# Router logits computed token-major into one PSUM bank, with the score transpose removed

A Trainium2 kernel in raw Bass, reviewed for correctness before it was run.

## The reference

~~~python
import math
import jax, jax.numpy as jnp
from jax import lax
import numpy as np
D_MODEL = 1024
BATCH = 1
SEQ = 1024
DEPTH = 2
CHUNK = 64
N_MIXERS = 2
N_SB_LAYERS = (DEPTH + 1) // 2
N_CV_LAYERS = DEPTH // 2
SB_HEADS = 16
SB_HEAD_DIM = D_MODEL // SB_HEADS
Q_BLOCK = 128
CONV_WIDTH = 31
N_EXPERTS = 16
N_GROUPS = 4
EXPERTS_PER_GROUP = N_EXPERTS // N_GROUPS
TOP_K = 2
D_EXPERT = 512
EXPERT_BLOCK = 256
NORM_EPS = 1e-6
kernel_name = "hybrid_stickbreak_conformer_groupmoe"
def rms_norm(x, g):
    xf = x.astype(jnp.float32)
    y = xf * lax.rsqrt(jnp.mean(xf * xf, axis=-1, keepdims=True) + NORM_EPS)
    return (y * g.astype(jnp.float32)).astype(x.dtype)
def layer_norm(x, g, b):
    xf = x.astype(jnp.float32)
    mu = jnp.mean(xf, axis=-1, keepdims=True)
    var = jnp.mean(jnp.square(xf - mu), axis=-1, keepdims=True)
    y = (xf - mu) * lax.rsqrt(var + NORM_EPS) * g.astype(jnp.float32) + b.astype(jnp.float32)
    return y.astype(x.dtype)
def modulate(h, shift, scale):
    return h * (1 + scale[:, None, :]) + shift[:, None, :]
def stick_breaking_attention(q, k, v):
    S = q.shape[2]
    inv_sqrt_d = 1.0 / math.sqrt(q.shape[-1])
    outs = []
    for qb in range(S // Q_BLOCK):
        q0, q1 = qb * Q_BLOCK, (qb + 1) * Q_BLOCK
        qi = q[:, :, q0:q1]
        kj = k[:, :, :q1]
        vj = v[:, :, :q1]
        z = jnp.einsum('bhqd,bhkd->bhqk', qi, kj).astype(jnp.float32) * inv_sqrt_d
        t_idx = q0 + jnp.arange(Q_BLOCK)[:, None]
        s_idx = jnp.arange(q1)[None, :]
        mask = s_idx < t_idx
        log_beta = jax.nn.log_sigmoid(z)
        log_1m_beta = jnp.where(mask, jax.nn.log_sigmoid(-z), 0.0)
        acc = lax.cumsum(log_1m_beta, axis=3, reverse=True) - log_1m_beta
        a = jnp.where(mask, jnp.exp(log_beta + acc), 0.0)
        outs.append(jnp.einsum('bhqk,bhkd->bhqd', a.astype(v.dtype), vj))
    return jnp.concatenate(outs, axis=2)
def stick_breaking_mixer(h, w_qkv, w_o):
    B, S, D = h.shape
    qkv = (h @ w_qkv).reshape(B, S, 3, SB_HEADS, SB_HEAD_DIM)
    q = qkv[:, :, 0].transpose(0, 2, 1, 3)
    k = qkv[:, :, 1].transpose(0, 2, 1, 3)
    v = qkv[:, :, 2].transpose(0, 2, 1, 3)
    o = stick_breaking_attention(q, k, v).transpose(0, 2, 1, 3).reshape(B, S, D)
    return o @ w_o
def conformer_conv_module(h, w_in, b_in, w_dw, b_dw, ln_g, ln_b, w_out, b_out):
    D = h.shape[-1]
    u = h @ w_in + b_in
    u = u[..., :D] * jax.nn.sigmoid(u[..., D:])
    u = lax.conv_general_dilated(
        u, w_dw[:, None, :].astype(u.dtype),
        window_strides=(1,), padding=[(CONV_WIDTH - 1, 0)],
        dimension_numbers=('NWC', 'WIO', 'NWC'), feature_group_count=D) + b_dw
    u = jax.nn.silu(layer_norm(u, ln_g, ln_b))
    return u @ w_out + b_out
def route(hf, w_router, b_router):
    T = hf.shape[0]
    scores = jax.nn.sigmoid((hf @ w_router).astype(jnp.float32))
    sel = scores + b_router.astype(jnp.float32)
    sel_g = sel.reshape(T, N_GROUPS, EXPERTS_PER_GROUP)
    group_score = jnp.sum(lax.top_k(sel_g, TOP_K)[0], axis=-1)
    g = jnp.argmax(group_score, axis=-1)
    in_group = jnp.take_along_axis(sel_g, g[:, None, None], axis=1)[:, 0]
    _, local = lax.top_k(in_group, TOP_K)
    idx = g[:, None] * EXPERTS_PER_GROUP + local
    w = jnp.take_along_axis(scores, idx, axis=1)
    w = w / jnp.sum(w, axis=-1, keepdims=True)
    return idx.astype(jnp.int32), w
def moe_ffn(h, w_router, b_router, w_gate, w_up, w_down):
    B, S, D = h.shape
    T = B * S
    TK = T * TOP_K
    hf = h.reshape(T, D)
    idx, wts = route(hf, w_router, b_router)
    flat_e = idx.reshape(-1)
    flat_tok = jnp.repeat(jnp.arange(T, dtype=jnp.int32), TOP_K)
    flat_w = wts.reshape(-1)
    counts = jax.ops.segment_sum(jnp.ones((TK,), jnp.int32), flat_e, num_segments=N_EXPERTS)
    padded = (counts + EXPERT_BLOCK - 1) // EXPERT_BLOCK * EXPERT_BLOCK
    pad_end = jnp.cumsum(padded)
    pad_start = pad_end - padded
    start = jnp.cumsum(counts) - counts
    order = jnp.argsort(flat_e)
    se = flat_e[order]
    dest = pad_start[se] + (jnp.arange(TK, dtype=jnp.int32) - start[se])
    n_rows = TK + N_EXPERTS * EXPERT_BLOCK
    n_blk = n_rows // EXPERT_BLOCK
    row_tok = jnp.full((n_rows,), T, jnp.int32).at[dest].set(flat_tok[order])
    row_w = jnp.zeros((n_rows,), jnp.float32).at[dest].set(flat_w[order])
    blk_e = jnp.minimum(jnp.searchsorted(pad_end, jnp.arange(n_blk) * EXPERT_BLOCK, side='right'),
                        N_EXPERTS - 1).astype(jnp.int32)
    h_pad = jnp.concatenate([hf, jnp.zeros((1, D), hf.dtype)], axis=0)
    xb = h_pad[row_tok].reshape(n_blk, EXPERT_BLOCK, D)
    def expert_block(args):
        xe, e = args
        return (jax.nn.silu(xe @ w_gate[e]) * (xe @ w_up[e])) @ w_down[e]
    yb = lax.map(expert_block, (xb, blk_e)).reshape(n_rows, D)
    y = jnp.zeros((T + 1, D), yb.dtype).at[row_tok].add(yb * row_w[:, None].astype(yb.dtype))
    return y[:T].reshape(B, S, D)
def setup_inputs(seed: int = 0) -> dict:
    key = jax.random.key(seed)
    ks = jax.random.split(key, 24)
    D, F, E = D_MODEL, D_EXPERT, N_EXPERTS
    nrm = lambda k, shape, s: jax.random.normal(k, shape, jnp.float32) * s
    return {
        "x": nrm(ks[0], (BATCH, SEQ, D), 1.0),
        "c": nrm(ks[1], (BATCH, D), 1.0),
        "norm1_g": 1.0 + nrm(ks[2], (DEPTH, D), 0.02),
        "norm2_g": 1.0 + nrm(ks[3], (DEPTH, D), 0.02),
        "w_ada": nrm(ks[4], (DEPTH, D, 6 * D), 0.5 * D ** -0.5),
        "b_ada": nrm(ks[5], (DEPTH, 6 * D), 0.02),
        "sb_w_qkv": nrm(ks[6], (N_SB_LAYERS, D, 3 * D), D ** -0.5),
        "sb_w_o": nrm(ks[7], (N_SB_LAYERS, D, D), D ** -0.5),
        "cv_w_in": nrm(ks[8], (N_CV_LAYERS, D, 2 * D), D ** -0.5),
        "cv_b_in": nrm(ks[9], (N_CV_LAYERS, 2 * D), 0.02),
        "cv_w_dw": nrm(ks[10], (N_CV_LAYERS, CONV_WIDTH, D), CONV_WIDTH ** -0.5),
        "cv_b_dw": nrm(ks[11], (N_CV_LAYERS, D), 0.02),
        "cv_ln_g": 1.0 + nrm(ks[12], (N_CV_LAYERS, D), 0.02),
        "cv_ln_b": nrm(ks[13], (N_CV_LAYERS, D), 0.02),
        "cv_w_out": nrm(ks[14], (N_CV_LAYERS, D, D), D ** -0.5),
        "cv_b_out": nrm(ks[15], (N_CV_LAYERS, D), 0.02),
        "w_router": nrm(ks[16], (D, E), D ** -0.5),
        "b_router": nrm(ks[17], (E,), 0.01),
        "moe_w_gate": nrm(ks[18], (DEPTH, E, D, F), D ** -0.5),
        "moe_w_up": nrm(ks[19], (DEPTH, E, D, F), D ** -0.5),
        "moe_w_down": nrm(ks[20], (DEPTH, E, F, D), F ** -0.5),
        "final_g": 1.0 + nrm(ks[21], (D,), 0.02),
    }
def reference(x, c, norm1_g, norm2_g, w_ada, b_ada, sb_w_qkv, sb_w_o,
              cv_w_in, cv_b_in, cv_w_dw, cv_b_dw, cv_ln_g, cv_ln_b, cv_w_out, cv_b_out,
              w_router, b_router, moe_w_gate, moe_w_up, moe_w_down, final_g):
    cond = jax.nn.silu(c)
    for layer in range(DEPTH):
        mod = cond @ w_ada[layer] + b_ada[layer]
        sh1, sc1, g1, sh2, sc2, g2 = jnp.split(mod, 6, axis=-1)
        h = modulate(rms_norm(x, norm1_g[layer]), sh1, sc1)
        j = layer // N_MIXERS
        if layer % N_MIXERS == 0:
            y = stick_breaking_mixer(h, sb_w_qkv[j], sb_w_o[j])
        else:
            y = conformer_conv_module(h, cv_w_in[j], cv_b_in[j], cv_w_dw[j], cv_b_dw[j],
                                      cv_ln_g[j], cv_ln_b[j], cv_w_out[j], cv_b_out[j])
        x = x + g1[:, None, :] * y
        h = modulate(rms_norm(x, norm2_g[layer]), sh2, sc2)
        x = x + g2[:, None, :] * moe_ffn(h, w_router, b_router,
                                        moe_w_gate[layer], moe_w_up[layer], moe_w_down[layer])
    return rms_norm(x, final_g)
_drawn_inputs = setup_inputs
def setup_inputs(seed=0):
    import zlib
    import numpy as np
    out = dict(_drawn_inputs(seed))
    spreads = {}
    factors = {'cv_b_in': 4.233,
     'cv_b_dw': 3.283,
     'cv_ln_g': 3.633,
     'cv_ln_b': 4.353,
     'cv_b_out': 3.555,
     'final_g': 2.75}
    for name, (base, spread) in spreads.items():
        noise = np.random.default_rng([zlib.crc32(name.encode()), seed]).standard_normal(out[name].shape)
        drawn = base * np.exp(spread * noise) if base else spread * noise
        out[name] = __import__('jax').numpy.asarray(drawn.astype(out[name].dtype))
    for name, factor in factors.items():
        out[name] = (out[name] * factor).astype(out[name].dtype)
    return out
~~~

## The kernel before

This version passed the check below.

Parts that the change does not touch are left out, as marked.

~~~python
from contextlib import ExitStack
import concourse.bass as bass
from concourse import mybir
P = 128
T, D, F, E = 1024, 1024, 512, 16
HEADS, HD = 16, 64
TT, DC = T // P, D // P
GROUPS, EPG = 4, 4
CW = 31
EPS = 1e-6
PIECE = DC * 512
ADA = 12
FIRST_ADA = 4
REST_ADA = 2 * ADA - FIRST_ADA
ADA_GROUPS = REST_ADA // 4
GROUP_AFTER = (4, 7, 9, 12, 14)
UNIT = 32
QUARTERS = P // UNIT
MINBLK = 2
MAXBLK = 2 * T // UNIT + MINBLK * (E - 2)
TABLE = MAXBLK + 4
PARTS = 4
QUARTER = D // QUARTERS
FIRST = 5
TILES = (FIRST, TT - FIRST)
WIDTH = (P * FIRST, T - P * FIRST)
TAPS = 4
TAP_SETS = 8
SUMMED = [(0, 3), (1, 0), (1, 1), (1, 2), (1, 3)]
VECTOR = [(0, c) for c in (0, 1, 2, 4, 5, 6, 7)] + [(1, c) for c in range(4, DC)]
TURNED = [(0, 0), (0, 1), (0, 2), (0, 4), (0, 3), (0, 5), (0, 6), (0, 7),
          (1, 4), (1, 0), (1, 5), (1, 1), (1, 2), (1, 6), (1, 3), (1, 7)]
GATED_AT = {(0, 19): 1, (1, 6): 2, (1, 25): 3, (2, 12): 4, (2, 30): 5, (3, 27): 6, (4, 15): 7, (4, 26): 8, (5, 6): 9,
            (5, 17): 10, (6, 3): 11, (6, 19): 12, (7, 8): 13, (7, 16): 14, (7, 22): 15}
KEPT_AT = {(0, 7): FIRST + 1, (0, 17): FIRST + 2}
MEASURED_AT, SCALED_AT = (7, 15), (7, 18)
TURNED_AFTER = {2: 0, 4: 1, 6: 2, 7: 3, 8: 4, 10: 5, 12: 6, 14: 7}
SUMMED_AFTER = {5: 0, 10: 1, 11: 2, 12: 3}
def trunk(nc, x, c_col, b_ada, final_g, vec_cols, b_out, b_router, w_router, w_ada, w_qkv, w_o, w_in, w_out,
          w_gate_up, w_down, w_taps, out):
    f32, i32 = mybir.dt.float32, mybir.dt.int32
    ALU, ACT, AX = mybir.AluOpType, mybir.ActivationFunctionType, mybir.AxisListType
    ds = bass.ds
    mod_dram = nc.dram_tensor("mod_rows", (2 * 6 * D,), f32, kind="Internal").ap()
    h_dram = [nc.dram_tensor(f"h_rows{l}", (T, D), f32, kind="Internal").ap() for l in range(2)]
    y_dram = [nc.dram_tensor(f"expert_rows{l}", (MAXBLK * UNIT, D), f32, kind="Internal").ap() for l in range(2)]
    ctx = ExitStack()
    with ctx:
        def sb(name, shape, dt=f32):
            return ctx.enter_context(nc.sbuf_tensor(name, shape, dt))
        def sem(name):
            return ctx.enter_context(nc.semaphore(name))
# ... lines 53 to 89 left out
        vslot = [kv[:, (2 + u) * PIECE:(3 + u) * PIECE] for u in range(2)]
        bias = oT[:, :, :].rearrange("p c t -> p (c t)").rearrange("p (u n) -> p u n", u=2)
        ada_first = [ring[:, 2, :], ring[:, 0, :], ring[:, 1, :], vslot[0]]
        cond_wide = kv[:, 2 * D:2 * D + 32 * DC].rearrange("p (c m) -> p c m", m=32)
# ... lines 94 to 96 left out
        vt = kv[:, 2 * PIECE:4 * PIECE].rearrange("p (s f) -> p s f", s=TT)
        beta, omega, prob = hT[:, 0:2, :], hT[:, 2:4, :], hT[:, 4:6, :]
        probT = [hT[:, 6:8, :], ring[:, 2, D:3 * D].rearrange("p (u t) -> p u t", u=2)]
        oTs = [oT[:, :, :], bcA[:, :].rearrange("p (c t) -> p c t", c=DC)]
        UW = T + CW - 1
        u_all = kv[:, 0:DC * UW].rearrange("p (c t) -> p c t", c=DC)
# ... lines 103 to 107 left out
        usig = kv[:, o_:o_ + 2 * WIDTH[0]].rearrange("p (b t) -> p b t", b=2)
        late_sums = kv[:, o_:o_ + 3 * WIDTH[1]].rearrange("p (b t) -> p b t", t=WIDTH[1])
        pflat = pbuf[:, :, :].rearrange("p b t -> p (b t)")
        tap_sums = [bcB[:, 0:WIDTH[0]], pflat[:, 1648:1648 + WIDTH[1]]] + [late_sums[:, b, :] for b in range(3)]
        w_tap = iota_i[:, :].bitcast(f32)
        fold = maskb[:, :].bitcast(f32)[:, 0:32]
        o_ += 2 * WIDTH[0]
        cv = kv[:, o_:o_ + 2 * WIDTH[0]].rearrange("p (b t) -> p b t", b=2)
        y_new = kv[:, o_:o_ + D]
        scT = oT[:, 0:2, :]
        hflat = hT[:, :, :].rearrange("p c t -> p (c t)")
        xg = [hflat[:, QUARTER * u:QUARTER * (u + 1)] for u in range(2)]
        xs = hflat[:, 768:768 + QUARTER]
        xs_c = xs.rearrange("p (c t) -> p c t", c=DC)
        xT = hflat[:, 512:768].rearrange("p (c t) -> p c t", c=DC)
        sg, ha, haT = hflat[:, 1024:1152], hflat[:, 1152:1280], hflat[:, 1280:1408]
        yo = [hflat[:, 1792 + QUARTER * u:1792 + QUARTER * (u + 1)] for u in range(2)]
        spare = kv[:, 3 * PIECE:4 * PIECE]
        wset = [[ring[:, 0, :], ring[:, 1, :]], [kv[:, 0:PIECE], kv[:, PIECE:2 * PIECE]],
                [hflat[:, DC * P * 4:DC * P * 8], spare]]
        wdown = [[ring[:, 2, D * f:D * (f + 1)] for f in range(QUARTERS)],
                 [kv[:, 2 * PIECE + D * f:2 * PIECE + D * (f + 1)] for f in range(QUARTERS)],
                 [bcA[:, :], bcB[:, :], oT[:, :, :].rearrange("p c t -> p (c t)"), pbuf[:, 0, 0:D]]]
        final_gain = ring[:, 2, 0:D]
        y_upper = [kv[:, D * b:D * (b + 1)] for b in range(4)]
        y_lower = [spare[:, D * t:D * (t + 1)] for t in range(4)] + wdown[2]
        hots = hflat[:, 2304:2304 + TT * (3 * UNIT + TABLE)].bitcast(mybir.dt.bfloat16)
        low_hot, low_row, low_tile = (
            hots[:, 2 * TT * UNIT * k:2 * TT * UNIT * (k + 1)].rearrange("p (n s) -> p n s", s=UNIT) for k in range(3))
        high_hot = hots[:, 6 * TT * UNIT:6 * TT * UNIT + 2 * TT * TABLE].rearrange("p (n b) -> p n b", b=TABLE)
        def tmp(n, w=E):
            return spare[:, n * P:n * P + TT * w].rearrange("p (t e) -> p t e", t=TT)
        route_both, route_run, reset = (
            spare[:, n * P:n * P + E * (TT + 1)].rearrange("p (e t) -> p e t", t=TT + 1) for n in (24, 26, 28))
        ps = ctx.enter_context(nc.psum_tensor("ps", [P, 8 * 512], f32))
        def bank(b, n=1):
# ... lines 144 to 171 left out
            sem("values_done"), sem("gates_done"), sem("usig_done"), sem("u_done"), sem("conv_done"))
        conv_turned, conv_kept, diag_made, taps_summed, taps_kept = (
            sem("conv_turned"), sem("conv_kept"), sem("diag_made"), sem("taps_summed"), sem("taps_kept"))
        ln_root, ln_scaled, bn_made, normed, turned_back, ln_done = (
            sem("ln_root"), sem("ln_scaled"), sem("bn_made"), sem("normed"), sem("turned_back"),
            sem("ln_done"))
        x_biased, shift_loaded = sem("x_biased"), [sem(f"shift_loaded{u}") for u in range(2)]
        out_done, out_kept, out_read, out_used = sem("out_done"), sem("out_kept"), sem("out_read"), sem("out_used")
        both = lambda name: [sem(f"{name}{l}") for l in range(2)]
        scT_made = both("scT_made")
        logits_done, score_done, picked, counted, hot_made = (
            both("logits_done"), both("score_done"), both("picked"), both("counted"), both("hot_made"))
        bounds_made, table_summed, table_made = both("bounds_made"), both("table_summed"), both("table_made")
        w_loaded = [[sem(f"w_loaded{s}{k}") for k in range(3)] for s in range(3)]
        warmed, idx_made, idx_next = sem("warmed"), both("idx_made"), both("idx_next")
        x_gathered = [[sem(f"x_gathered{l}{u}") for u in range(2)] for l in range(2)]
        x_turned, x_scaled, xT_kept = both("x_turned"), both("x_scaled"), both("xT_kept")
        up_done, silu_done, ha_made, haT_kept = both("up_done"), both("silu_done"), both("ha_made"), both("haT_kept")
        down_done, y_kept = both("down_done"), both("y_kept")
        stored = both("stored")
        y_gathered = [sem(f"y_gathered{b}") for b in range(4)]
        x_added, rows_stored = both("x_added"), both("rows_stored")
        y_stored = [[sem(f"y_stored{l}{u}") for u in range(2)] for l in range(2)]
        dve_step, g_loaded = sem("dve_step"), sem("g_loaded")
        final_made, lower_landed = sem("final_made"), [sem(f"lower_landed{b}") for b in range(2)]
        block = ctx.enter_context(nc.Block())
        MOD = [(0, 0, 1, 2), (0, 3, 4, 5), (1, 0, 1, 2), (1, 3, 4, 5), (0, 3, 4, 5), (1, 3, 4, 5)]
# ... lines 199 to 204 left out
        PAIRS = TT * DC
# ... lines 206 to 209 left out
        def z_of(p, u):
            qb = p // DC
            return bank(2 * u + p % 2) if qb < TT // 2 else bank(2 * u, 2)
        def wo_bank(qb, half):
            return bank(7) if qb < TT - 1 else bank(2 + half)
        def turn_bank(n, t):
            if n == 1:
                return 4 * (t % 2)
            return (2, 4, 2, 4, 2, 0, 2, 0)[t] if n == 3 else (0, 2, 0, 2, 4, 2, 4, 2)[t] if n == 0 else 0 if t >= FIRST else 2 * (t % 2)
        def logits_bank(l, half):
            return 4 + half if l else 7 - half
        def turned_there(n, t):
            return max([k for k in range(t) if turn_bank(n, k) == turn_bank(n, t)], default=-1)
        def gates_bank(i):
            return (4, 6, 2)[2 * i % 3]
        def values_bank(i):
            return (4, 6, 2)[(2 * i + 1) % 3]
        def parts(h, b):
            return ps[:, 512 * b:512 * (b + 2 - h)].rearrange("p (b t) -> p b t", t=512)[
                :, :, 0:WIDTH[h] // (2 - h)]
        def first_column(t):
            return P * t if t < 3 else 512 + P * (t - 3)
        FIRST_PARTS = ((0, 3), (3, FIRST))
# ... lines 233 to 238 left out
        def shifted(n, q):
# ... lines 240 to 244 left out
            return (bcA, bcB)[q // 2][:, w * (q % 2):w * (q % 2 + 1)]
        tap_set = oT[:, :, :].rearrange("p c t -> p (c t)")
        def sums_bank(n):
            return (0, 3, 7, 5, 3)[n]
        def reduced_after(cc):
            return sum(cc >= after for after in GROUP_AFTER)
        def mod_row(l, j):
            return mod_dram[(6 * l + j) * D:(6 * l + j + 1) * D].partition_broadcast(P)
# ... lines 253 to 260 left out
        def _(sp):
            sp.dma_start(cols[:, :], vec_cols).then_inc(cols_loaded, 16)
            sp.dma_start(wr[:, :, :], w_router).then_inc(cols_loaded, 16)
            sp.dma_start(brt[:, :], b_router.partition_broadcast(P)).then_inc(cols_loaded, 16)
            def load_x(h):
                tiles = slice(TT // 2 * h, TT // 2 * (h + 1))
# ... lines 267 to 310 left out
            def experts(l):
                if l:
                    sp.wait_ge(score_done[l], 1)
                    first_expert(l, 2, 0)
                    for b in range(4):
# ... lines 316 to 397 left out
        def _(pool):
# ... lines 399 to 467 left out
            for qb in range(TT):
# ... lines 469 to 471 left out
                if qb in (3, 4):
                    if qb == 3:
                        pool.wait_ge(zeros_made, 1)
                    pool.dma_start(y_dram[qb - 3][MINBLK * E * UNIT:, :].rearrange("(b p) d -> p b d", p=P),
                                   ring[:, 2, 0:D].unsqueeze(1).to_broadcast([P, (MAXBLK - MINBLK * E) * UNIT // P, D])).then_inc(
                                       stored[qb - 3], 16)
            after_wait = ln_var
            def moe(l):
                for b in range(4):
                    pool.wait_ge(h_stored[b], 16 * TT // 4 * (l + 1))
                nc.gpsimd.memset(idx_now[:, :], 0).then_inc(idx_made[l], 1)
                pool.wait_ge(score_done[l], 1)
                pool.wait_ge(idx_made[l], 1)
                pool.indirect_dma_start(
# ... lines 486 to 552 left out
        def _(act):
# ... lines 554 to 557 left out
            def square(n, t):
                if n == 1:
                    spare_row = ring[:, 2, 3 * D:4 * D] if t < TT - 1 else bcB[:, :]
                else:
                    spare_row = oT[:, :, :].rearrange("p c t -> p (c t)")
                nc.scalar.activation(spare_row, xtile(t), ACT.Square,
                                     accum_out=ss[:, t:t + 1]).then_inc(sq_done, 1)
                act.wait_ge(sq_done, TT * n + t + 1)
            def roots(n, t, tiles=1):
                nc.scalar.activation(rstd[:, t:t + tiles], ss[:, t:t + tiles], ACT.Sqrt, bias=eps[:, :],
                                     scale=1.0 / D).then_inc(root_done, tiles)
            def norm_keep(n, t):
                act.wait_ge(h_turned, TT * n + t + 1)
                for c in range(4):
                    ins = nc.scalar.activation(hT[:, c, t * P:(t + 1) * P],
                                               bank(turn_bank(n, t))[:, c * P:(c + 1) * P], ACT.Identity,
                                               bias=modc[:, n, 0, c:c + 1], scale=modc[:, n, 1, c:c + 1])
                ins.then_inc(h_kept, 1)
            def keep_scores(l, half):
                act.wait_ge(logits_done[l], half + 1)
                nc.scalar.activation(scT[:, half, :], bank(logits_bank(l, half))[:, 0:P], ACT.Sigmoid).then_inc(scT_made[l], 1)
            def keep_rows(g):
                if g >= 2:
                    act.wait_ge(row_stored[g % 2], 64 * (g // 2))
                act.wait_ge(ada_reduced, g + 1)
                nc.scalar.activation(ada_out[:, g % 2, :], bank(4 + g % 2), ACT.Copy).then_inc(row_kept, 1)
            act.wait_ge(const_made, 2)
            for h in range(2):
                act.wait_ge(x_loaded[h], 16)
                for t in range(TT // 2 * h, TT // 2 * (h + 1)):
                    square(0, t)
                roots(0, TT // 2 * h, TT // 2)
                for t in range(TT // 2 * h, TT // 2 * (h + 1)):
# ... lines 591 to 593 left out
                    else:
                        act.wait_ge(h_turned, t + 1)
                        nc.scalar.activation(hT[:, 0:4, t * P:(t + 1) * P],
                                             bank(turn_bank(0, t)).rearrange("p (c j) -> p c j", c=4), ACT.Copy
                                             ).then_inc(h_kept, 1)
# ... lines 599 to 662 left out
                    keep_outputs((p - 2) // 4)
                if p >= 19 and (p - 19) % DC == 0:
                    act.wait_ge(x_made, 2 * ((p - 19) // DC) + 2)
                    square(1, (p - 19) // DC)
            act.wait_ge(x_made, 2 * (TT - 1))
            square(1, TT - 2)
            roots(1, TT - 2)
            keep_outputs(2 * TT - 1)
            def moe(l):
                keep_scores(l, 1)
                def silu(b):
                    act.wait_ge(up_done[l], b + 1)
                    nc.scalar.activation(sg, bank(0)[:, 0:P], ACT.Silu).then_inc(silu_done[l], 1)
                def store(b, half):
                    act.wait_ge(y_kept[l], b + 2)
                    for q in range(QUARTERS):
                        act.dma_start(y_dram[l][ds(b * UNIT, UNIT), QUARTER * q:QUARTER * (q + 1)],
                                      yo[half][UNIT * q:UNIT * (q + 1), :]
                                      ).then_inc(y_stored[l][half], 16)
# ... lines 682 to 690 left out
                store(2 * pairs - 1, 1)
                nc.scalar.activation(table_ahead[:, l:l + 1], eps[:, :], ACT.Sqrt)
                for u in range(2):
                    act.wait_ge(x_gathered[l][u], 16 * pairs)
                    act.wait_ge(y_stored[l][u], 16 * QUARTERS * pairs)
                nc.scalar.activation(ss[:, 0:1], eps[:, :], ACT.Copy).then_inc(rows_stored[l], 1)
            act.wait_ge(modc_made, 4)
            for t in range(4):
                norm_keep(1, t)
            act.wait_ge(x_made, 2 * TT)
            square(1, TT - 1)
            roots(1, TT - 1)
            norm_keep(1, 4)
            nc.scalar.activation(table_ahead[:, 3:4], eps[:, :], ACT.Sigmoid)
            norm_keep(1, 5)
            norm_keep(1, 6)
            keep_scores(0, 0)
            norm_keep(1, 7)
            moe(0)
            def gate(i):
                h, c = i // DC, i % DC
                act.wait_ge(gates_done, i + 1)
                if i >= 2:
                    act.wait_ge(u_done, i - 1)
                if i == 0:
                    for t0, t1 in FIRST_PARTS:
                        at = 512 * gates_bank(0) + first_column(t0)
                        ins = nc.scalar.activation(usig[:, 0, P * t0:P * t1], ps[:, at:at + P * (t1 - t0)], ACT.Sigmoid,
                                                   bias=b_in_c[:, 8:9])
                    ins.then_inc(usig_done, 1)
                    return
                nc.scalar.activation(in_parts(h, usig[:, i % 2, 0:WIDTH[h]]), parts(h, gates_bank(i)), ACT.Sigmoid,
                                     bias=b_in_c[:, 8 + c:9 + c]).then_inc(usig_done, 1)
            for t in range(TT + 2):
# ... lines 725 to 770 left out
            def bn_root(g, n):
                act.wait_ge(bn_made, g + n)
                nc.scalar.activation(ln_var[:, g:g + n], bn_all[:, g:g + n, 1], ACT.Sqrt,
                                     bias=eps[:, :]).then_inc(ln_root, n)
            nc.scalar.activation(table_ahead[:, 2:3], eps[:, :], ACT.Sqrt)
            bn_root(0, FIRST)
# ... lines 777 to 799 left out
            for n in range(3, 7):
                keep_out(n)
                keep_chunk(n + 9)
            nc.scalar.activation(table_ahead[:, 2:3], eps[:, :], ACT.Sqrt)
            bn_root(FIRST, TILES[1])
            keep_out(7)
# ... lines 806 to 827 left out
            norm_keep(3, 1)
            norm_keep(3, 2)
            late_square(6)
            roots(3, 6)
            norm_keep(3, 3)
            norm_keep(3, 4)
            late_square(7)
            roots(3, 7)
            norm_keep(3, 5)
            keep_scores(1, 0)
            norm_keep(3, 6)
            norm_keep(3, 7)
            moe(1)
            for t in range(TT):
                act.wait_ge(x_added[1], t + 1)
                square(4, t)
                roots(4, t)
        @block.vector
        def _(dve):
# ... lines 847 to 851 left out
            V = nc.vector
            for n, dst in enumerate((tokid[:, :], pref_g[:, :, :].rearrange("p t g -> p (t g)"),
                                     pref_e[:, :, :].rearrange("p t e -> p (t e)"))):
                dve.wait_ge(const_made, 3 + n)
# ... lines 856 to 908 left out
            for t in range(TT // 2, TT):
                norm_keep(0, t)
            V.memset(oT[:, :, :], 0.0).then_inc(bias_zeroed, 1)
            dve.wait_ge(h_turned, TT)
            def sum_pieces(g, first=False):
# ... lines 914 to 965 left out
            norm_scale(1, 5)
            norm_keep(1, 0)
            norm_scale(1, 6)
            norm_keep(1, 1)
            norm_keep(1, 2)
            add_projection(TT - 1, 0)
            norm_keep(1, 3)
            add_projection(TT - 1, 1)
            def moe(l):
                sc, sel, rank, best = (tmp(n) for n in range(4))
                beats = spare[:, 4 * P:7 * P].rearrange("p (n j s) -> p n j s", j=EPG, s=EPG - 1)
                chosen = spare[:, 7 * P:9 * P].rearrange("p (k t e) -> p k t e", k=2, t=TT)
                gs, same, group = (tmp(n, GROUPS) for n in (10, 11, 12))
                top = tmp(13, 1)
                padded, ends, zero = (spare[:, (16 + n) * P:(16 + n) * P + E] for n in range(3))
                first_row = tmp(19)
                products = spare[:, 20 * P:22 * P].rearrange("p (k t e) -> p k t e", k=2, t=TT)
                def mark(ins):
                    steps[0] += 1
                    ins.then_inc(dve_step, 1)
                    return steps[0]
                def after(count):
                    dve.wait_ge(dve_step, count)
                def grouped(ap):
                    return ap.rearrange("p t (g j) -> p (t g) j", j=EPG)
                V.memset(reset[:, :, 1:], 1.0)
                V.memset(reset[:, :, 0], 0.0)
                V.memset(route_both[:, :, 0], 0.0)
                V.memset(zero, 0.0)
                V.memset(bounds[:, :], 0).then_inc(y_kept[l], 1)
                dve.wait_ge(score_done[l], 1)
                dve.wait_ge(cols_loaded, 48)
                score = bank(6)[:, 0:TT * 32].rearrange("p (t e) -> p t e", t=TT)[:, :, 0:E]
                biased = mark(V.tensor_tensor(sel, score, brt[:, :].unsqueeze(1).to_broadcast([P, TT, E]), ALU.add))
                V.tensor_copy(sc, score)
                after(biased)
                s4 = grouped(sel)
                for d in range(1, EPG):
                    V.tensor_tensor(beats[:, :, 0:EPG - d, d - 1], s4[:, :, 0:EPG - d], s4[:, :, d:EPG], ALU.is_lt)
                    ins = V.tensor_tensor(beats[:, :, d:EPG, EPG - 1 - d], s4[:, :, 0:EPG - d], s4[:, :, d:EPG],
                                          ALU.is_ge)
                step(ins)
                step(V.tensor_reduce(grouped(rank), beats, AX.X, ALU.add))
                step(V.scalar_tensor_tensor(grouped(best), grouped(rank), 2.0, s4, ALU.is_lt, ALU.mult))
                step(V.tensor_reduce(gs.rearrange("p t g -> p (t g)"), grouped(best), AX.X, ALU.add))
                step(V.tensor_reduce(top, gs, AX.X, ALU.max))
                step(V.tensor_tensor(same, gs, top.to_broadcast([P, TT, GROUPS]), ALU.is_equal))
                step(V.tensor_tensor(same, same, pref_g[:, :, :], ALU.mult))
                step(V.tensor_reduce(top, same, AX.X, ALU.max))
                step(V.tensor_tensor(group, same, top.to_broadcast([P, TT, GROUPS]), ALU.is_equal))
                in_group = group.rearrange("p t g -> p (t g)").unsqueeze(2).to_broadcast([P, TT * GROUPS, EPG])
                by_group = "p t (g j) -> p t g j"
                both_picked = mark(V.scalar_tensor_tensor(
                    route_both[:, :, 1:].rearrange("p (g j) t -> p t g j", j=EPG), rank.rearrange(by_group, j=EPG), 2.0,
                    group.unsqueeze(3).to_broadcast([P, TT, GROUPS, EPG]), ALU.is_lt, ALU.mult))
                for k in range(2):
                    V.scalar_tensor_tensor(grouped(chosen[:, k, :, :]), grouped(rank), float(k), in_group, ALU.is_equal,
                                           ALU.mult)
                after(both_picked)
                flat = [ap.rearrange("p e t -> p (e t)") for ap in (route_run, reset, route_both)]
                V.tensor_tensor_scan(flat[0], flat[1], flat[2], 0.0, ALU.mult, ALU.add).then_inc(picked[l], 1)
# ... lines 1027 to 1031 left out
                last, odd = ends[:, E - 1:E], slot_i[:, 0, 0:1]
                started = mark(V.tensor_tensor(padded, ends, padded, ALU.subtract))
                copied = mark(V.tensor_copy(odd, last))
                after(started)
                placed = mark(V.tensor_tensor(first_row, bank(5)[:, 0:P].rearrange("p (t e) -> p t e", t=TT),
                                              padded.unsqueeze(1).to_broadcast([P, TT, E]), ALU.add))
# ... lines 1038 to 1187 left out
            V.memset(u_all[:, :, 0:CW - 1], 0.0)
            V.tensor_reduce(fold, ident[:, :].rearrange("p (j m) -> p m j", j=TAPS), AX.X, ALU.add).then_inc(diag_made, 1)
            def gated(i):
                h, c = i // DC, i % DC
# ... lines 1192 to 1294 left out
            for t in range(TT + 1):
# ... lines 1296 to 1299 left out
                if t:
                    norm_scale(4, t - 1)
        @block.tensor
        def _(pe):
            mm = nc.tensor.matmul
            pe.wait_ge(cond_made, 2)
            def modulation(n):
                if n < 3:
                    pe.wait_ge(at_loaded[(n + 2) % 3], 16)
                for c in range(DC):
                    q = c % QUARTERS
                    if n == 3 and c % 4 == 0:
                        pe.wait_ge(last_loaded[c // 4], 16)
                    ins = mm(bank(4 + n)[32 * q:32 * q + 32, :], cond_wide[:, c, :],
                             ada_first[n][:, 512 * c:512 * c + 512],
                             start=(c < QUARTERS), stop=(c >= QUARTERS), skip_group_check=True)
                ins.then_inc(ada_used, 1)
            def turn_modulation(n):
                pe.wait_ge(ada_row, n + 1)
                for c in range(4 * n, 4 * n + 4):
                    ins = mm(bank(4)[:, c:c + 1], kv[:, c * P:(c + 1) * P], ones[:, 0:1], start=True, stop=True)
                if n == FIRST_ADA - 1:
                    ins.then_inc(row_turned, 1)
            def turn(n, t):
                pe.wait_ge(h_made, TT * n + t + 1)
                if turned_there(n, t) >= 0:
                    turned(n, turned_there(n, t))
                for c in range(DC):
                    ins = nc.tensor.transpose(bank(turn_bank(n, t), 2)[:, c * P:(c + 1) * P],
                                              hrow(n, t)[:, c * P:(c + 1) * P], ident[:, :])
                ins.then_inc(h_turned, 1)
            def turned(n, t):
                pe.wait_ge(h_kept, TT * n + t + 1)
                pe.wait_ge(h_kept2, TT * n + t + 1)
            def logits(n, half):
                tiles = range(TT // 2 * half, TT // 2 * (half + 1))
                for t in tiles:
                    turned(n, t)
                for c in range(DC):
                    for g, t in enumerate(tiles):
                        ins = mm(bank(logits_bank(n // 2, half))[32 * g:32 * g + 32, 0:P], wr[:, c, :], hT[:, c, t * P:(t + 1) * P],
                                 start=(c == 0), stop=(c == DC - 1), skip_group_check=True)
                ins.then_inc(logits_done[n // 2], 1)
            def project_rows(cc, half, chunks):
                j, q = cc // 4, cc % 4
                for c in chunks:
                    if half == 0 and cc == 0:
                        pe.wait_ge(chunk_made, c + 1)
                    ins = mm(bank(qk_bank(cc) + half), ring[:, j % 3, D * q + P * c:D * q + P * c + P],
                             hT[:, c, 512 * half:512 * half + 512], start=(c == 0), stop=(c == DC - 1))
                return ins
            pe.wait_ge(const_made, 2)
# ... lines 1352 to 1371 left out
            project_rows(1, 0, range(DC // 2, DC))
            turned(0, TT - 1)
            reduced = 0
            for cc in range(16):
# ... lines 1376 to 1393 left out
            for t in range(TT):
# ... lines 1395 to 1398 left out
                for half in range(2):
# ... lines 1400 to 1402 left out
                    ins.then_inc(proj_done, 1)
            def scores(p):
                qb, c = p // DC, p % DC
                w = (qb + 1) * P
# ... lines 1407 to 1414 left out
                for u in range(2):
                    mm(z_of(p, u)[:, w - P:w], identb[:, :], maskb[:, :], start=False, stop=True).then_inc(z_done, 1)
            def turn_probabilities(p, u):
                qb, g = p // DC, 2 * p + u
# ... lines 1419 to 1439 left out
            def project(qb, half, chunks):
                for c in chunks:
# ... lines 1442 to 1449 left out
                    if c % 4 == 0:
                        pe.wait_ge(oT_kept, 2 * qb + c // 4 + 1)
                    ins = mm(wo_bank(qb, half), oTs[qb % 2][:, c, :], ring[:, half, 512 * c:512 * c + 512],
                             start=(c == 0), stop=(c == DC - 1))
                    if c == DC - 1:
                        ins.then_inc(wo_done, 1)
            pe.wait_ge(proj_kept, 24)
            for p in range(PAIRS + 2):
                if p < PAIRS:
                    scores(p)
                if 1 <= p <= PAIRS:
                    turn_probabilities(p - 1, 0)
# ... lines 1462 to 1470 left out
            project(TT - 1, 0, range(DC // 2))
            turn(1, 0)
            project(TT - 1, 1, range(DC // 2))
            turn(1, 1)
            turn(1, 2)
            project(TT - 1, 0, range(DC // 2, DC))
            turn(1, 3)
            project(TT - 1, 1, range(DC // 2, DC))
            def moe(l):
                pe.wait_ge(scT_made[l], 2)
                for half in range(2):
                    ins = nc.tensor.transpose(bank(6)[:, P * half:P * half + P], scT[:, half, :], ident[:, :])
                ins.then_inc(score_done[l], 1)
                pe.wait_ge(picked[l], 1)
                mm(bank(5)[:, P:P + E], ones[:, :], route_run[:, :, TT], start=True, stop=True)
                mm(bank(5)[:, 0:P], upper[:, :], route_both[:, :, 1:].rearrange("p e t -> p t e"), start=True, stop=False)
                mm(bank(5)[:, 0:P], ones[:, :], route_run[:, :, 0:TT].rearrange("p e t -> p t e"), start=False,
                   stop=True).then_inc(counted[l], 1)
                def load_ends(experts):
                    return [pe.value_load(bounds[0:1, e + 1:e + 2], min_val=MINBLK * (e + 1), max_val=MAXBLK)
                            for e in experts]
                pe.wait_ge(bounds_made[l], 1)
                ends = load_ends(range(E // 2))
                for k, low in enumerate((low_row, low_tile)):
                    pe.wait_ge(hot_made[l], k + 1)
                    for n in range(2 * TT):
                        for q in range(QUARTERS):
                            ins = mm(bank(6)[UNIT * q:UNIT * (q + 1), 0:TABLE], low[:, n, :], high_hot[:, n, :],
                                     start=(n == 0 and k == 0), stop=(n == 2 * TT - 1 and k == 1),
                                     skip_group_check=True)
                ins.then_inc(table_summed[l], 1)
                ends += load_ends(range(E // 2, E))
                def gate_up(b, s, first_unit=False):
# ... lines 1504 to 1506 left out
                    for c in range(DC):
                        for q in range(QUARTERS):
                            ins = mm(bank(0)[UNIT * q:UNIT * (q + 1), 0:2 * P], xT[:, c, :],
                                     wset[s][q // 2][:, 512 * c + 256 * (q % 2):512 * c + 256 * (q % 2) + 256],
                                     start=(c == 0), stop=(c == DC - 1), skip_group_check=True)
                    ins.then_inc(up_done[l], 1)
                def down(b, s):
                    pe.wait_ge(haT_kept[l], b + 1)
                    pe.wait_ge(y_kept[l], b + 1)
                    for f in range(QUARTERS):
                        for q in range(QUARTERS):
                            ins = mm(bank(6)[UNIT * q:UNIT * (q + 1), 0:QUARTER], haT[:, UNIT * f:UNIT * (f + 1)],
                                     wdown[s][f][:, QUARTER * q:QUARTER * (q + 1)],
                                     start=(f == 0), stop=(f == QUARTERS - 1), skip_group_check=True)
                    ins.then_inc(down_done[l], 1)
                def expert(e):
# ... lines 1523 to 1529 left out
                    with pe.Fori(first + 1, ends[e]) as b:
                        gate_up(b, s)
                        pe.wait_ge(w_loaded[s][2], pieces)
                        down(b - 1, s)
                for e in range(E):
                    expert(e)
                down(ends[-1] - 1, 1)
            turn(1, 4)
            turn(1, 5)
            logits(1, 0)
            turn(1, 6)
            turn(1, 7)
            logits(1, 1)
            moe(0)
            def first_input(t, part):
                pe.wait_ge(cv_loaded[part], 16 * PARTS)
                turned(2, t)
                to = ps[:, 512 * (gates_bank, values_bank)[part](0):][:, first_column(t):first_column(t) + P]
                for k in range(DC):
                    ins = mm(to, ring[:, part, 512 * k:512 * k + P], hT[:, k, t * P:(t + 1) * P],
                             start=(k == 0), stop=(k == DC - 1), skip_group_check=True)
                if t == FIRST - 1:
                    ins.then_inc((gates_done, values_done)[part], 1)
            def gated_input(i, part):
# ... lines 1554 to 1558 left out
                for b in range(2 - h):
                    at = WIDTH[0] * h + w * b
                    for k in range(DC):
                        ins = mm(bank((gates_bank, values_bank)[part](i) + b)[:, 0:w],
                                 ring[:, j % 3, 512 * k + P * (c % 4):512 * k + P * (c % 4) + P],
                                 hT[:, k, at:at + w], start=(k == 0), stop=(k == DC - 1))
                ins.then_inc((gates_done, values_done)[part], 1)
            def turn_chunk(n):
# ... lines 1567 to 1682 left out
            project_out(6, 0)
            turn(3, 1)
            project_out(6, 1)
            turn(3, 2)
            project_out(7, 0)
            turn(3, 3)
            turn(3, 4)
            project_out(7, 1)
            turn(3, 5)
            logits(3, 0)
            turn(3, 6)
            turn(3, 7)
            logits(3, 1)
            moe(1)
def kernel(**inputs):
    import numpy as np
    import concourse.bacc as bacc
    from concourse.bass_utils import run_bass_kernel_spmd
    a = {k: np.asarray(v) for k, v in inputs.items()}
    def pieces(w, k, order=None):
        w = w.reshape(-1, k, P, w.shape[-1] // 512, 512).transpose(0, 3, 2, 1, 4)
        w = w.reshape(-1, P, k * 512)
# ... lines 1705 to 1745 left out
    for name, v in data.items():
        v = np.ascontiguousarray(v)
        arrays[f"in_{name}"] = v
        args.append(nc.dram_tensor(f"in_{name}", v.shape, mybir.dt.from_np(v.dtype), kind="ExternalInput").ap())
    out = nc.dram_tensor("out_x", (T, D), mybir.dt.float32, kind="ExternalOutput").ap()
# ... lines 1751 to 1754 left out
~~~

## The change

The router product is turned around. Each tile of `hT` becomes the stationary operand and `wr[:, c, 0:E]` the moving one, so logits come out with tokens on partitions, 16 columns per tile, all eight tiles in one PSUM bank. One Sigmoid on ScalarE then writes the scores straight to SBUF, which removes the `scT` buffer, the two PE transposes and the `scT_made` semaphores. Logits are issued tile by tile between the last turns, so that little router work is left after the last tile arrives.

~~~diff
--- before.py
+++ after.py
@@ -113,9 +113,8 @@
         fold = maskb[:, :].bitcast(f32)[:, 0:32]
         o_ += 2 * WIDTH[0]
         cv = kv[:, o_:o_ + 2 * WIDTH[0]].rearrange("p (b t) -> p b t", b=2)
         y_new = kv[:, o_:o_ + D]
-        scT = oT[:, 0:2, :]
         hflat = hT[:, :, :].rearrange("p c t -> p (c t)")
         xg = [hflat[:, QUARTER * u:QUARTER * (u + 1)] for u in range(2)]
         xs = hflat[:, 768:768 + QUARTER]
         xs_c = xs.rearrange("p (c t) -> p c t", c=DC)
@@ -177,9 +176,8 @@
             sem("ln_done"))
         x_biased, shift_loaded = sem("x_biased"), [sem(f"shift_loaded{u}") for u in range(2)]
         out_done, out_kept, out_read, out_used = sem("out_done"), sem("out_kept"), sem("out_read"), sem("out_used")
         both = lambda name: [sem(f"{name}{l}") for l in range(2)]
-        scT_made = both("scT_made")
         logits_done, score_done, picked, counted, hot_made = (
             both("logits_done"), both("score_done"), both("picked"), both("counted"), both("hot_made"))
         bounds_made, table_summed, table_made = both("bounds_made"), both("table_summed"), both("table_made")
         w_loaded = [[sem(f"w_loaded{s}{k}") for k in range(3)] for s in range(3)]
@@ -215,10 +213,11 @@
         def turn_bank(n, t):
             if n == 1:
                 return 4 * (t % 2)
             return (2, 4, 2, 4, 2, 0, 2, 0)[t] if n == 3 else (0, 2, 0, 2, 4, 2, 4, 2)[t] if n == 0 else 0 if t >= FIRST else 2 * (t % 2)
-        def logits_bank(l, half):
-            return 4 + half if l else 7 - half
+        def logits_bank(l):
+            return 4 if l else 7
+        scores = spare[:, 0:TT * E]
         def turned_there(n, t):
             return max([k for k in range(t) if turn_bank(n, k) == turn_bank(n, t)], default=-1)
         def gates_bank(i):
             return (4, 6, 2)[2 * i % 3]
@@ -572,11 +571,11 @@
                     ins = nc.scalar.activation(hT[:, c, t * P:(t + 1) * P],
                                                bank(turn_bank(n, t))[:, c * P:(c + 1) * P], ACT.Identity,
                                                bias=modc[:, n, 0, c:c + 1], scale=modc[:, n, 1, c:c + 1])
                 ins.then_inc(h_kept, 1)
-            def keep_scores(l, half):
-                act.wait_ge(logits_done[l], half + 1)
-                nc.scalar.activation(scT[:, half, :], bank(logits_bank(l, half))[:, 0:P], ACT.Sigmoid).then_inc(scT_made[l], 1)
+            def keep_scores(l):
+                act.wait_ge(logits_done[l], TT)
+                nc.scalar.activation(scores, bank(logits_bank(l))[:, 0:TT * E], ACT.Sigmoid).then_inc(score_done[l], 1)
             def keep_rows(g):
                 if g >= 2:
                     act.wait_ge(row_stored[g % 2], 64 * (g // 2))
                 act.wait_ge(ada_reduced, g + 1)
@@ -668,9 +667,9 @@
             square(1, TT - 2)
             roots(1, TT - 2)
             keep_outputs(2 * TT - 1)
             def moe(l):
-                keep_scores(l, 1)
+                keep_scores(l)
                 def silu(b):
                     act.wait_ge(up_done[l], b + 1)
                     nc.scalar.activation(sg, bank(0)[:, 0:P], ACT.Silu).then_inc(silu_done[l], 1)
                 def store(b, half):
@@ -703,9 +702,8 @@
             norm_keep(1, 4)
             nc.scalar.activation(table_ahead[:, 3:4], eps[:, :], ACT.Sigmoid)
             norm_keep(1, 5)
             norm_keep(1, 6)
-            keep_scores(0, 0)
             norm_keep(1, 7)
             moe(0)
             def gate(i):
                 h, c = i // DC, i % DC
@@ -833,9 +831,9 @@
             norm_keep(3, 4)
             late_square(7)
             roots(3, 7)
             norm_keep(3, 5)
-            keep_scores(1, 0)
+            nc.scalar.activation(table_ahead[:, 3:4], eps[:, :], ACT.Sigmoid)
             norm_keep(3, 6)
             norm_keep(3, 7)
             moe(1)
             for t in range(TT):
@@ -971,9 +969,10 @@
             add_projection(TT - 1, 0)
             norm_keep(1, 3)
             add_projection(TT - 1, 1)
             def moe(l):
-                sc, sel, rank, best = (tmp(n) for n in range(4))
+                sel, rank, best = (tmp(n) for n in range(1, 4))
+                sc = scores.rearrange("p (t e) -> p t e", t=TT)
                 beats = spare[:, 4 * P:7 * P].rearrange("p (n j s) -> p n j s", j=EPG, s=EPG - 1)
                 chosen = spare[:, 7 * P:9 * P].rearrange("p (k t e) -> p k t e", k=2, t=TT)
                 gs, same, group = (tmp(n, GROUPS) for n in (10, 11, 12))
                 top = tmp(13, 1)
@@ -994,12 +993,9 @@
                 V.memset(zero, 0.0)
                 V.memset(bounds[:, :], 0).then_inc(y_kept[l], 1)
                 dve.wait_ge(score_done[l], 1)
                 dve.wait_ge(cols_loaded, 48)
-                score = bank(6)[:, 0:TT * 32].rearrange("p (t e) -> p t e", t=TT)[:, :, 0:E]
-                biased = mark(V.tensor_tensor(sel, score, brt[:, :].unsqueeze(1).to_broadcast([P, TT, E]), ALU.add))
-                V.tensor_copy(sc, score)
-                after(biased)
+                step(V.tensor_tensor(sel, sc, brt[:, :].unsqueeze(1).to_broadcast([P, TT, E]), ALU.add))
                 s4 = grouped(sel)
                 for d in range(1, EPG):
                     V.tensor_tensor(beats[:, :, 0:EPG - d, d - 1], s4[:, :, 0:EPG - d], s4[:, :, d:EPG], ALU.is_lt)
                     ins = V.tensor_tensor(beats[:, :, d:EPG, EPG - 1 - d], s4[:, :, 0:EPG - d], s4[:, :, d:EPG],
@@ -1330,16 +1326,13 @@
                 ins.then_inc(h_turned, 1)
             def turned(n, t):
                 pe.wait_ge(h_kept, TT * n + t + 1)
                 pe.wait_ge(h_kept2, TT * n + t + 1)
-            def logits(n, half):
-                tiles = range(TT // 2 * half, TT // 2 * (half + 1))
-                for t in tiles:
-                    turned(n, t)
+            def logits(n, t):
+                turned(n, t)
                 for c in range(DC):
-                    for g, t in enumerate(tiles):
-                        ins = mm(bank(logits_bank(n // 2, half))[32 * g:32 * g + 32, 0:P], wr[:, c, :], hT[:, c, t * P:(t + 1) * P],
-                                 start=(c == 0), stop=(c == DC - 1), skip_group_check=True)
+                    ins = mm(bank(logits_bank(n // 2))[:, E * t:E * (t + 1)], hT[:, c, t * P:(t + 1) * P], wr[:, c, 0:E],
+                             start=(c == 0), stop=(c == DC - 1), skip_group_check=True)
                 ins.then_inc(logits_done[n // 2], 1)
             def project_rows(cc, half, chunks):
                 j, q = cc // 4, cc % 4
                 for c in chunks:
@@ -1476,12 +1469,8 @@
             project(TT - 1, 0, range(DC // 2, DC))
             turn(1, 3)
             project(TT - 1, 1, range(DC // 2, DC))
             def moe(l):
-                pe.wait_ge(scT_made[l], 2)
-                for half in range(2):
-                    ins = nc.tensor.transpose(bank(6)[:, P * half:P * half + P], scT[:, half, :], ident[:, :])
-                ins.then_inc(score_done[l], 1)
                 pe.wait_ge(picked[l], 1)
                 mm(bank(5)[:, P:P + E], ones[:, :], route_run[:, :, TT], start=True, stop=True)
                 mm(bank(5)[:, 0:P], upper[:, :], route_both[:, :, 1:].rearrange("p e t -> p t e"), start=True, stop=False)
                 mm(bank(5)[:, 0:P], ones[:, :], route_run[:, :, 0:TT].rearrange("p e t -> p t e"), start=False,
@@ -1535,12 +1524,15 @@
                     expert(e)
                 down(ends[-1] - 1, 1)
             turn(1, 4)
             turn(1, 5)
-            logits(1, 0)
+            for t in range(4):
+                logits(1, t)
             turn(1, 6)
+            logits(1, 4)
             turn(1, 7)
-            logits(1, 1)
+            for t in range(5, TT):
+                logits(1, t)
             moe(0)
             def first_input(t, part):
                 pe.wait_ge(cv_loaded[part], 16 * PARTS)
                 turned(2, t)
@@ -1688,12 +1680,15 @@
             turn(3, 3)
             turn(3, 4)
             project_out(7, 1)
             turn(3, 5)
-            logits(3, 0)
+            for t in range(5):
+                logits(3, t)
             turn(3, 6)
+            logits(3, 5)
             turn(3, 7)
-            logits(3, 1)
+            for t in range(6, TT):
+                logits(3, t)
             moe(1)
 def kernel(**inputs):
     import numpy as np
     import concourse.bacc as bacc
~~~

## The check

The check is the build for the chip, then a run in the instruction-level simulator with its race detector on. The run must end, and the outputs must be finite and agree with the reference within bounds. The ways it can end:

A. it passes
B. a data race: two accesses to the same memory (SBUF, PSUM or DRAM) that nothing orders, a PSUM bank conflict among them
C. a semaphore race: a wait that different increments can meet, or an increment or clear that is not ordered with a wait and can change what the wait sees
D. deadlock or hang: instructions wait on each other for ever, whether the build finds the cycle, the simulator stops, or the run times out
E. NaN or inf turns up in an output or on the way
F. wrong values: finite, but they differ from the reference by more than the check allows
G. a read of memory that was never written or still holds another tile's data, or an access out of bounds
H. the build refuses the kernel: no space, an operand or instruction that the hardware rules do not allow, or a check of the builder such as low-precision accumulation
I. the chip stops the program with an error

## The review, before the run

**Bank 4 in layer 1 (highest risk).** `logits_bank(1)` is bank 4. `turn_bank(3, t)` is `(2,4,2,4,2,0,2,0)[t]`, so tile 3 is the last tile transposed into banks 4 and 5. ScalarE evacuates bank 4 in `norm_keep(3, 3)`, reading `bank(turn_bank(n, t))[:, c * P:(c + 1) * P]` for c = 0 to 3.

The old `logits(3, 0)` ran `turned(n, t)` for tiles 0 to 3 before its first matmul. That also protected the bank. The new `logits(n, t)` waits only for its own tile.

PE's waits up to the first new matmul are these:
- `turn(3, 2)` waits for tile 0 kept, and `turn(3, 3)` for tile 1.
- `turn(3, 4)` waits for tile 2, so `h_kept` >= 27.
- `turn(3, 5)` uses bank 0. No earlier tile of n = 3 used it, so `turned_there` gives -1 and there is no kept-wait, only `h_made` >= 30.
- `logits(3, 0)` waits for `h_kept` >= 25, which is already met.

`logits(3, 0)`, `(3, 1)` and `(3, 2)` then write bank 4 columns 0 to 47. Tile 3's chunk 0 may still be there; its release is `h_kept` >= 28. That wait first appears in `logits(3, 3)`, after the three writes.

An indirect order could come through `h_made` 30. It needs `roots(3, 5)`, but ScalarE runs `late_square(6)`, `roots(3, 6)` and only then `norm_keep(3, 3)`. Even the later `roots(3, 6)` precedes that read. `project_out(7, 1)` sits between and buys time. Its body is not shown, but any wait on an output read or an earlier keep would not cover `norm_keep(3, 3)`. VectorE's half of the evacuation counts on `h_kept2` and says nothing about ScalarE's read. So PE's write and ScalarE's read of bank 4 appear unordered. The PSUM page of the Trainium skill calls for semaphore-guarding PSUM by bank and quadrant.

**Bank 7 in layer 0: safe.** `turn_bank(1, t)` uses only banks 0/1 and 4/5. `wo_bank` moves to banks 2 and 3 for the last block. Before the first logits, `turn(1, 4)` and `turn(1, 5)` have waited for tiles 2 and 3, by which time VectorE has read block 6's projection.

**Accumulation bits: safe.** Each tile's eight matmuls finish before the next tile's `start`. A start clears the bank's bits and leaves its data, so earlier tiles keep their logits. `first_input` uses the same pattern.

**Semaphore counts: safe in the code shown.** `logits_done[l]` gets eight increments and ScalarE waits for `TT`. `score_done[l]` gets one, now from ScalarE. VectorE, the pool queue and the sync queue wait for 1. Through `logits_done`, that still implies PE has finished reading `hT`.

**`spare[:, 0:128]`: safe.** It was already `tmp(0)`; only its writer changes. The earlier `vt` reads are PE instructions before the logits. VectorE's early memsets use other slots. `sel` starts at `tmp(1)`. VectorE reads after `score_done`.

**Name `scores`: safe.** PE's `def scores(p)` is local to the PE function. ScalarE and VectorE see the outer buffer.

**Deadlock: none found.** `logits(1, 4)` and `logits(3, 4)` need only tiles already turned. Each interleaved wait depends on earlier PE work.

**Shapes and numerics: safe.** The 128×128 stationary and 128×16 moving operands give `[128, 16]`. The contraction order over c is unchanged, the bias add is unchanged, and the layout matches `"p (t e) -> p t e"`. The Sigmoid reads all 128 written columns, so no unwritten data is read.

**Least trust:** `for t in range(5): logits(3, t)` directly after `turn(3, 5)`.

Chances: A 0.15, B 0.75, C 0.02, D 0.02, E 0.01, F 0.02, G 0.01, H 0.02, I 0.00.

Forecast: B.

## The result

The version failed with a data race.

~~~text
PsumBankConflict: PSUM bank conflict (core 0): PE WRITE(ps) and the earlier Activation READ(ps) both use PSUM bank 4, partitions 0-31, and nothing orders them: the earlier instruction is Activation instruction #1133 and engine PE is only synchronized with Activation instructions through #1127. Two engines may not access one 2048-byte PSUM bank within the same 32-partition quadrant at the same time, reads included and whether or not their bytes overlap (here partitions 0-127 on Activation and 0-127 on PE): the bank is one single-ported RAM per partition and the hardware does not arbitrate. On trn2 the NEFF runs to completion and NRT reports TRAINIUM_NC_ERROR_TYPE_PSUM_COLLISION (NRT_EXEC_COMPLETED_WITH_ERR, code 1004), a colliding read can return corrupted data and a colliding Activation or DVE write is mostly dropped; measured for every pairing of a PE write, an Activation read or write and a DVE read or write in one block, clean across quadrants and across banks. Order the two with a semaphore wait, or put them on different banks. (neuron-cc's scheduler fences such pairs, in a pass concourse does not run; Tile serializes the accesses to each PSUM bank.)
Prior Instruction I-3300 : ACT Activation out=[dt.float32@hT_set+3456:[[8192, 128], [1, 128]]] in=[dt.float32@ps_set+2432:[[4096, 128], [1, 128]], dt.float32@modc_set+51:[[96, 128], [1, 1]], dt.float32@modc_set+59:[[96, 128], [1, 1]], 0] func=ActivationFunctionType.Identity  update:S[h_kept]++1
Current Instruction I-12694 :  PE Matmult wait:S[h_kept2]>=25 out=[dt.float32@ps_set+2048:[[4096, 128], [1, 16]]] in=[dt.float32@wr_set:[[256, 128], [1, 16]], dt.float32@hT_set:[[8192, 128], [1, 128]]] start_tensor_calc=True stop_tensor_calc=False tile_size=(128, 128) tile_position=(0, 0) 
~~~

## The repair

A later version passed the same check. Against the failing version:

~~~diff
--- before.py
+++ after.py
@@ -1675,18 +1675,19 @@
             project_out(6, 0)
             turn(3, 1)
             project_out(6, 1)
             turn(3, 2)
             project_out(7, 0)
             turn(3, 3)
             turn(3, 4)
             project_out(7, 1)
             turn(3, 5)
+            turned(3, 3)
             for t in range(5):
                 logits(3, t)
             turn(3, 6)
             logits(3, 5)
             turn(3, 7)
             for t in range(6, TT):
                 logits(3, t)
             moe(1)
 def kernel(**inputs):
~~~

## Why

The fault is a lost wait. `logits_bank(1)` is bank 4. `turn_bank(3, t)` is `(2,4,2,4,2,0,2,0)[t]`, so tile 3's transposes are the last to fill bank 4 (and 5). ScalarE empties bank 4 in `norm_keep(3, 3)`. Its last activation carries `ins.then_inc(h_kept, 1)` and brings `h_kept` to 28, that is TT * 3 + 3 + 1.

The tool's operands identify both sides.
- **Reader:** it takes `ps_set+2432`, which is 4 * 512 + 384: bank 4, chunk 3. It writes `hT_set+3456`, which is 3 * 1024 + 3 * 128: chunk 3 of tile 3. `modc_set+51` is 48 + 3, so n = 3. This is the last activation of `norm_keep(3, 3)`.
- **Writer:** it takes `wr_set` and `hT_set` at offset 0 and writes 16 columns at `ps_set+2048`, with `start_tensor_calc=True`. Its wait is `h_kept2` >= 25, the one from `turned(3, 0)`. This is the first matmul of `logits(3, 0)`.

On PE the `h_kept` waits for n = 3 before that matmul, in the code shown, are:
- `turn(3, 2)`: 25
- `turn(3, 3)`: 26
- `turn(3, 4)`: 27
- `turn(3, 5)`: none, because bank 0 has no earlier tile and `turned_there` gives -1
- `logits(3, 0)`: 25 again

The wait for 28 comes only in `logits(3, 3)`, after three tiles have written bank 4. The tool says PE is synchronized through Activation #1127, while the read is #1133. That fits a wait of 27: `norm_keep(3, 2)` would end at #1127, then `late_square(6)`, `roots(3, 6)` and four activations end at #1133. The fit counts `late_square` as one instruction, though its body is left out, and counts no wait as an instruction of its own.

The version before used bank 4 too, since `4 + half` with half 0 is 4. It was safe because `logits(3, 0)` ran `turned(n, t)` for tiles 0 to 3 before its first matmul. Those waits protected the operand `hT` and, through tile 3, also the output bank. Splitting the function per tile kept the first duty and dropped the second.

The repair is the single line `turned(3, 3)` before the loop. It waits for `h_kept` >= 28, so all four reads of bank 4 are finished before PE writes it. This is a real ordering cure, not a silenced check: the increment sits on the last reading instruction and ScalarE is the engine that owns the read. The `h_kept2` half of the wait covers VectorE's share of the tile. The reported conflict does not need it, and `logits(3, 3)` asks for it shortly afterwards in any case. The cost is that tiles 0 to 2 may start their logits later.

The removed transposes, the removed `scT`, the token-major layout, the new `score_done` producer and the early Sigmoid load have nothing to do with the failure. All of them remain in the version that passed. Layer 0 uses bank 7, which `turn_bank(1, t)` never touches, and the repair does not alter its loops.

The evidence does not settle whether the two instructions overlap in time in the simulated schedule. The message says only that nothing orders them.

## On a chip

Yes, if the two meet in time: the tool message and the Trainium skill's PSUM page say the hardware does not arbitrate such a pair, that the run ends with status 1004 and that the colliding read can return wrong data. By the code, the new matmuls could also overwrite columns 0 to 47 of bank 4 before ScalarE has read chunk 0 of tile 3. No run on a chip is shown.

## The review in hindsight

The review was right and named the exact place. The deciding step was listing PE's `h_kept` waits up to the first new matmul (in values 25, 26, 27, none, 25) against a release value of 28. It had also noticed that the old loop of waits "also protected the bank".

It also looked for an indirect order through `h_made`, and closed it by the position of `norm_keep(3, 3)` after `roots(3, 6)` in ScalarE's program. One link there, that `h_made` 30 "needs `roots(3, 5)`", rests on lines left out above.

The review feared the loss of chunk 0. The tool named the read of chunk 3, whose columns do not overlap the write. The bank rule ignores byte overlap, and the review had cited that rule, so the conclusion stands either way.

## What to carry to other kernels

When a batch of waits is split so that each step waits only for its own input, check what else the batch protected, above all the last reader of the output's PSUM bank. For each new first write to a bank, find the last access, read or write, by each other engine and the semaphore value its completion gives, then look for a wait of at least that value, or one that implies it, earlier in the writer's program. Disjoint columns of one bank are no excuse: the rule is per bank and 32-partition quadrant.
